# A change to a kernel

A Trainium2 kernel in Tile. Each change is traced through the code before it is run; then its result is given, and at the end why.

## The inputs

From the reference program:

~~~python
D_MODEL = 1024
BATCH = 1
SEQ = 512
DEPTH = 1
CTX_LEN = 256
GRID_W = 64
ROPE_BASE = 10000.0
NORM_EPS = 1e-6
DA_HEADS = 4
DA_QK_DIM = 64
DA_V_DIM = 2 * DA_QK_DIM
DA_WIDTH = DA_HEADS * DA_V_DIM
Q_BLOCK = 128
GLA_HEADS = 4
GLA_K_DIM = 64
GLA_V_DIM = 128
GLA_WIDTH = GLA_HEADS * GLA_V_DIM
GLA_GATE_RANK = 16
GLA_GATE_TAU = 16.0
GLA_CHUNK = 64
MIX_WIDTH = DA_WIDTH + GLA_WIDTH
IN_PROJ_SIZES = (DA_HEADS * 2 * DA_QK_DIM, DA_HEADS * 2 * DA_QK_DIM, DA_WIDTH,
                 GLA_HEADS * GLA_K_DIM, GLA_HEADS * GLA_K_DIM, GLA_WIDTH, GLA_WIDTH,
                 GLA_GATE_RANK, GLA_GATE_RANK)
IN_PROJ_DIM = sum(IN_PROJ_SIZES)
N_GROUPS = 4
EXPERTS_PER_GROUP = 8
N_EXPERTS = N_GROUPS * EXPERTS_PER_GROUP
TOP_K = 2
EXPERT_HIDDEN = 512
DISPATCH_BLOCK = 128
DEPTH_2 = 2
D_FF = 2816
FFN_RES_SCALE = 0.5
A_HEADS = 8
A_HEAD_DIM = 64
A_PATTERNS = ((128, 1), (512, 4), (2048, 16))
A_BLOCK = 128
B_HEADS = 4
B_HEAD_DIM = 128
B_CONV = 4
B_CHUNK = 64
C_GROUPS = 4
def setup_inputs(seed=0):
    out = dict(first_inputs(seed))
    for name, value in second_inputs(seed + 1).items():
        if name != "x":
            out[name + "_2"] = value
    return out
def setup_inputs(seed=0):
    import zlib
    import numpy as np
    out = dict(_drawn_inputs(seed))
    spreads = {}
    factors = {'norm_mix_g': 3.892,
     'da_lambda': 6.947,
     'da_subln_g': 36.155,
     'gla_gate_b': 3.247,
     'gla_norm_g': 8.0,
     'router_group_b': 44.168,
     'router_expert_b': 29.824,
     'odd_conv_b_2': 3.826,
     'odd_d_skip_2': 9.578,
     'norm_ffn_g': 8.0}
    for name, (base, spread) in spreads.items():
        noise = np.random.default_rng([zlib.crc32(name.encode()), seed]).standard_normal(out[name].shape)
        drawn = base * np.exp(spread * noise) if base else spread * noise
        out[name] = jnp.asarray(drawn.astype(out[name].dtype))
    for name, factor in factors.items():
        out[name] = (out[name] * factor).astype(out[name].dtype)
    return out
~~~

## The kernel

This version passes the check below. Parts that the changes do not touch are left out, as marked.

~~~python
from contextlib import ExitStack
import concourse.bass as bass
import concourse.tile as tile
from concourse import mybir
F32 = mybir.dt.float32
F32R = mybir.dt.float32r
I32 = mybir.dt.int32
AF = mybir.ActivationFunctionType
OP = mybir.AluOpType
AX = mybir.AxisListType
PSUM = bass.MemoryType.PSUM
EPS = 1e-6
D = 1024
KD = D // 128
T = 512
NT = T // 128
NCONST = {}
def const_array():
# ... lines 19 to 37 left out
    for k, v in parts.items():
        NCONST[k] = (n, n + v.shape[1])
        n += v.shape[1]
        arrs.append(v.astype(np.float32))
    return np.ascontiguousarray(np.concatenate(arrs, axis=1))
class Env:
    def __init__(self, ctx, tc, cst, wbufs, whbufs, heap):
        self.tc = tc
        self.nc = tc.nc
        self.const = ctx.enter_context(tc.tile_pool(name="const", bufs=1))
        self.dram = ctx.enter_context(tc.tile_pool(name="dram", bufs=1, space=bass.MemoryType.DRAM))
        words = heap * 512 + wbufs * 2048 + whbufs * 1024
        at = (self.nc.sbuf_base + 31) // 32 * 32
        self.nc.alloc_sbuf_tensor("arena", [128, words], F32)
        self.arena = at
# ... lines 53 to 60 left out
        self.free_at = {i: 0 for i in range(heap)}
        self.clock = 0
        self.held = {}
        self.low = heap
        self.zone = 16
        self.tmp = ctx.enter_context(tc.tile_pool(name="tmp", bufs=3))
        self.ps = ctx.enter_context(tc.tile_pool(name="ps", bufs=1, space=PSUM))
        self.banks(mm=range(0, 4), aux=range(4, 8))
        self.cst = self.const.tile([128, cst.shape[1]], F32, name="cst")
# ... lines 70 to 76 left out
    def place(self, name, words, dt, at):
        self.nname += 1
        return self.nc.alloc_sbuf_tensor_at(f"{name}_{self.nname}", [128, words], dt, offset=self.arena + 4 * at).ap()
    def g(self, name, dt=F32, n=1):
        best = None
        for i in range(self.nslot - n + 1):
            if all(i + k in self.free_at for k in range(n)):
                zone = (i < self.zone) != (n >= 4)
                age = (zone, i % min(n, 4) > 0, max(self.free_at[i + k] for k in range(n)))
                if best is None or age < best[0]:
                    best = (age, i)
        assert best is not None, (name, [(v[1], v[3]) for v in self.held.values()])
        i = best[1]
        for k in range(n):
            del self.free_at[i + k]
        self.low = min(self.low, len(self.free_at))
        ap = self.place(name, n * 512, dt, i * 512)
        self.held[id(ap)] = (ap, i, n, name)
        return ap
    def free(self, *aps):
        self.clock += 1
        for ap in aps:
            _, i, n, _ = self.held.pop(id(ap))
            for k in range(n):
                self.free_at[i + k] = self.clock
    def small(self, shape, name, dt=F32, bufs=2):
        return self.tmp.tile(shape, dt, name=name, bufs=bufs)
# ... lines 104 to 119 left out
    def cols(self, name, rows):
        n = rows.shape[0]
        out = self.const.tile([128, n], F32, name=name)
        for r0 in range(0, n, 128):
            m = min(128, n - r0)
            t = self.tmp.tile([128, 128], F32, tag="colr", name="colr", bufs=2)
            self.nc.sync.dma_start(t[:m], rows[r0:r0 + m])
            p = self.aux()
            self.nc.tensor.transpose(p[:, :m], t[:m, :], self.ident[:m, :m])
            self.nc.vector.tensor_copy(out[:, r0:r0 + m], p[:, :m])
        return out
    def banks(self, **sets):
        self.sets = {k: list(v) for k, v in sets.items()}
    def bank(self, which="mm"):
        s = self.sets[which]
        s.append(s.pop(0))
        return self.ps.tile([128, 512], F32, tag=f"b{s[-1]}", name="bank", bufs=1)
    def aux(self):
        return self.bank("aux")
    def split(self, hi, lo, src):
        self.nc.scalar.copy(hi, src)
        self.nc.vector.tensor_tensor(lo, src, hi, op=OP.subtract)
    def more_raw(self, n):
        self.ring = self.himore + self.ring
        for i in range(n):
            ap = self.g("once", n=4)
            self.once.append((self.held[id(ap)][1] * 512, ap))
    def less_raw(self):
        self.ring = [o for o in self.ring if o not in self.himore]
    def used_w(self, *views):
        for v in views:
            for i, (w, ap) in enumerate(self.lent):
                if w is v:
                    self.free(ap)
                    del self.lent[i]
                    break
    def load_w(self, src, kt, w):
# ... lines 157 to 159 left out
        else:
            o = self.ring.pop(0)
            self.ring.append(o)
        v, r = (self.place("raw", kt * w, t, o).rearrange("p (k f) -> p k f", k=kt) for t in (F32, F32R))
        if ap is not None:
            self.lent.append((v, ap))
        self.nc.sync.dma_start(v, src.rearrange("(k p) f -> p k f", p=128))
        return v, r
    def load_split(self, src, kt, w, pw=None):
        v, lov = self.load_w(src, kt, w)
        pieces = {}
        pw = pw or min(w, 128 if kt == 8 else 512)
        pk = min(kt, 1024 // pw)
        for c in range(0, w, pw):
            for k in range(0, kt, pk):
                kn = min(pk, kt - k)
                cn = min(pw, w - c)
                self.hiring.append(self.hiring.pop(0))
                h = self.place("whi", kn * cn, F32R, self.hiring[-1]).rearrange("p (k f) -> p k f", k=kn)
                self.nc.scalar.copy(h, v[:, k:k + kn, c:c + cn])
                self.nc.vector.tensor_tensor(lov[:, k:k + kn, c:c + cn], v[:, k:k + kn, c:c + cn], h,
                                             op=OP.subtract)
                pieces[k // pk, c // pw] = h
        def at(k, c0, c1):
            c = c0 // pw
            return pieces[k // pk, c][:, k % pk, c0 - c * pw:c1 - c * pw], lov[:, k, c0:c1]
        return at
    def mm3(self, out, pairs):
        n = len(pairs)
        for i, (ah, al, bh, bl) in enumerate(pairs):
            self.nc.tensor.matmul(out, ah, bh, start=i == 0, stop=False)
            self.nc.tensor.matmul(out, ah, bl, start=False, stop=False)
            self.nc.tensor.matmul(out, al, bh, start=False, stop=i == n - 1)
    def rstd(self, out, ssum, n, scale=1.0):
        k = 1.0 / (scale * scale)
        self.nc.scalar.activation(out, ssum, AF.Sqrt, bias=self.eps_col(EPS * k), scale=k / n)
        self.nc.vector.reciprocal(out, out)
    def eps_col(self, v):
        if v not in self._eps:
            t = self.const.tile([128, 1], F32, name=f"eps{len(self._eps)}")
# ... lines 200 to 220 left out
    def transpose(self, out, in_):
        self.nc.tensor.transpose(out, in_, self.ident)
    def norm_rows(self, src, gain=None):
        nc = self.nc
        ss = self.tmp.tile([128, 1], F32, name="n_ss")
        rs = self.tmp.tile([128, 1], F32, name="n_rs")
        xn = self.g("xn", n=2)
        nc.scalar.activation(xn, src, AF.Square, accum_out=ss)
        self.rstd(rs, ss, D)
        if gain is None:
            nc.vector.tensor_scalar(xn, src, rs, None, op0=OP.mult)
        else:
            nc.vector.scalar_tensor_tensor(xn, src, rs, gain, op0=OP.mult, op1=OP.mult)
        return xn
    def new_x(self):
        return self.g("xh", F32R, 8), self.g("xl", F32R, 8)
    def norm_to_T(self, src, t, gain, xh, xl):
        nc = self.nc
        xn = self.norm_rows(src, gain)
        xh, xl = (v.rearrange("p (k t) -> p k t", k=KD) for v in (xh, xl))
        tt = slice(t * 128, (t + 1) * 128)
        for q in range(KD // 4):
            kk = slice(q * 4, q * 4 + 4)
# ... lines 244 to 247 left out
            self.split(xh[:, kk, tt], xl[:, kk, tt], pv)
        self.free(xn)
    def add_norm(self, h, y, gain, scale=1.0):
        nc = self.nc
        ss = self.tmp.tile([128, 2], F32, name="a_ss")
        rs = self.tmp.tile([128, 1], F32, name="a_rs")
# ... lines 254 to 265 left out
GROUPS = ((0, 8), (8, 8), (16, 6))
def halves(first):
    return ((0, 256), (256, 512)) if first else ((0, 512),)
def proj_T(E, w, c0, xh, xl, evac, first=False):
    at = E.load_split(w[:, c0:c0 + 256], KD, 256)
    banks = [E.bank(), E.bank()]
    for a, b in halves(first):
        for m in range(2):
            E.mm3(banks[m][:, a:b], [at(k, m * 128, m * 128 + 128) + (xh[:, k, a:b], xl[:, k, a:b])
                                     for k in range(KD)])
    for m in range(2):
        evac(m, banks[m])
def proj_T1(E, w, c0, xh, xl):
    at = E.load_split(w[:, c0:c0 + 128], KD, 128)
    bank = E.bank()
    E.mm3(bank, [at(k, 0, 128) + (xh[:, k, :], xl[:, k, :]) for k in range(KD)])
    return bank
def proj_tok(E, w, c0, xh, xl, evac):
    at = E.load_split(w[:, c0:c0 + 256], KD, 256, pw=256)
    for i in range(NT // 2):
        bank = E.bank()
# ... lines 287 to 290 left out
def conv4(E, bank, col, bias=0.0):
    nc = E.nc
    cv = E.g("cv")
    nc.scalar.activation(cv, bank, AF.Identity, scale=col(3))
    for s in (1, 2, 3):
        nc.vector.scalar_tensor_tensor(cv[:, s:], bank[:, :T - s], col(3 - s), cv[:, s:], op0=OP.mult, op1=OP.add)
    nc.scalar.activation(cv, cv, AF.Silu, bias=bias)
# ... lines 298 to 302 left out
    nc.scalar.activation(t, t, AF.Exp, scale=-1.0)
    nc.scalar.activation(t, t, AF.Ln, bias=E.eps_col(1.0))
    nc.vector.scalar_tensor_tensor(out, x, 0.0, t, op0=OP.max, op1=OP.add)
def ffn(E, xh_, xl_, wg, wu, wd, y, done):
    nc = E.nc
    xh, xl = (t.rearrange("p (k t) -> p k t", k=KD) for t in (xh_, xl_))
    for gi, (k0, kg) in enumerate(GROUPS):
        acts = []
        for cc in range(kg // 2):
            c0 = (k0 + 2 * cc) * 128
            g = E.load_split(wg[:, c0:c0 + 256], KD, 256)
            u = E.load_split(wu[:, c0:c0 + 256], KD, 256)
            banks = [(E.bank(), E.bank()) for m in range(2)]
# ... lines 316 to 330 left out
        last = gi == len(GROUPS) - 1
        if last:
            E.free(xh_, xl_)
        ch = {}
# ... lines 335 to 361 left out
def blk(t, i):
    return t[:, i * 128:(i + 1) * 128]
def tiles4(t):
    return t.rearrange("p (a b) -> p a b", a=4)
class Even:
    def __init__(self, E, a, xh, xl):
        self.E, self.xh_, self.xl_ = E, xh, xl
        self.xh, self.xl = (t.rearrange("p (k t) -> p k t", k=KD) for t in (xh, xl))
        self.w, self.wout = a["even_w_in"], a["even_w_out"]
        self.a = a
    def scalars(self):
        E, nc, a = self.E, self.E.nc, self.a
# ... lines 374 to 376 left out
        bank = proj_T1(E, self.w, 3592 - 128, self.xh, self.xl)
        raw = E.g("raw")
# ... lines 379 to 390 left out
        nc.vector.tensor_tensor(g, g, alog.unsqueeze(1).to_broadcast(sh), op=OP.mult)
# ... lines 392 to 407 left out
        E, nc = self.E, self.E.nc
# ... lines 409 to 418 left out
        E, nc = self.E, self.E.nc
# ... lines 420 to 429 left out
    def prep(self, h, q, k, v):
        E, nc = self.E, self.E.nc
# ... lines 432 to 435 left out
        sc = E.small([128, 3, NT], "dsc", bufs=2)
# ... lines 437 to 524 left out
        E, nc = self.E, self.E.nc
# ... lines 526 to 528 left out
        S = st3(0, 1)
        nc.gpsimd.memset(S, 0.0)
        o = [E.g("od") for i in range(2)]
        po = None
# ... lines 533 to 568 left out
        E, nc = self.E, self.E.nc
# ... lines 570 to 578 left out
        E, nc = self.E, self.E.nc
# ... lines 580 to 607 left out
        E, nc = self.E, self.E.nc
# ... lines 609 to 619 left out
    def attention(self, j, qa, ka, va):
        E, nc = self.E, self.E.nc
        lnc = E.c("lnc")
        for m in range(2):
            pts = []
            for e in range(2):
                es = slice(e * 64, e * 64 + 64)
                b0, b1, b2 = E.aux(), E.aux(), E.aux()
                where = {0: (b0, 0), 1: (b1, 0), 2: (b2, 0), 3: (b1, 384)}
                for qt in range(NT):
# ... lines 630 to 635 left out
                    mx = E.small([128, 1], "d_mx", bufs=4)
                    nc.vector.tensor_reduce(mx, p, axis=AX.X, op=OP.max, negate=True)
                    den = E.small([128, 1], "d_den", bufs=4)
# ... lines 639 to 652 left out
            for jt in range(NT):
                for e in range(2):
                    c0 = (jt % 2) * 256 + (2 * m + e) * 64
# ... lines 656 to 664 left out
        E = self.E
# ... lines 666 to 684 left out
def out_proj(E, w, o, y, done):
    ch = [E.load_split(w[k * 128:(k + 2) * 128, :], 2, D, pw=512) for k in range(0, 8, 2)]
# ... lines 687 to 701 left out
class Odd:
    def __init__(self, E, a, xh, xl):
        self.E, self.xh_, self.xl_ = E, xh, xl
        self.xh, self.xl = (t.rearrange("p (k t) -> p k t", k=KD) for t in (xh, xl))
        self.a, self.w = a, a["odd_w_in"]
    def scalars(self):
        E, nc, a = self.E, self.E.nc, self.a
# ... lines 709 to 720 left out
        bank = proj_T1(E, self.w, 5152 - 128, self.xh, self.xl)
        raw = E.g("raw")
# ... lines 723 to 732 left out
        nc.scalar.activation(av, av, AF.Exp, scale=-1.0)
        nc.scalar.activation(av, av, AF.Ln, bias=E.eps_col(1.0))
        nc.vector.scalar_tensor_tensor(self.dt, x, 0.0, av, op0=OP.max, op1=OP.add)
        nc.vector.tensor_tensor(av, self.dt, alog.unsqueeze(1).to_broadcast(sh), op=OP.mult)
# ... lines 737 to 756 left out
        bank = proj_T1(self.E, self.w, c0, self.xh, self.xl)
        return conv4(self.E, bank, lambda k: cw[:, k * 24 + i:k * 24 + i + 1], cb[:, i:i + 1])
    def group_BC(self, g):
        E, nc = self.E, self.E.nc
# ... lines 761 to 775 left out
        E, nc = self.E, self.E.nc
# ... lines 777 to 797 left out
    def quad(self, q, BC, x, z, y):
        E, nc = self.E, self.E.nc
# ... lines 800 to 804 left out
        S = None
        sring = E.g("ostate")
        sr = [sring[:, 0:256], sring[:, 256:512]]
        for i in range(2):
# ... lines 809 to 839 left out
            for a in range(2):
# ... lines 841 to 848 left out
                if t < NT - 1:
# ... lines 850 to 859 left out
                    S = Sn
# ... lines 861 to 876 left out
    def group_out(self, g, y, acc, done):
        E, nc = self.E, self.E.nc
        gw = E.g("gw")
        src = self.a["odd_out_norm_w"]
        nc.sync.dma_start(gw, bass.AP(tensor=src.tensor, offset=src.offset + g * 512, ap=[[0, 128], [1, 512]]))
        w = self.a["odd_w_out"]
        ch = [E.load_split(w[g * 512:(g + 1) * 512, c * 512:(c + 1) * 512], 4, 512) for c in range(2)]
        for t in range(NT):
# ... lines 885 to 895 left out
            E.split(oh, ol, p)
            for c in range(2):
                pb = E.bank()
                E.mm3(pb, [(blk(oh, k), blk(ol, k)) + ch[c](k, 0, 512) for k in range(4)])
                if g == 0:
                    acc[t, c] = E.g("y")
                    nc.scalar.copy(acc[t, c], pb)
# ... lines 903 to 909 left out
        E = self.E
# ... lines 911 to 930 left out
L = 256
LC = L // 128
def rope_tables():
# ... lines 934 to 936 left out
    t = np.arange(T)
# ... lines 938 to 941 left out
    return np.ascontiguousarray(np.concatenate([np.cos(ang), np.sin(ang) * sign], axis=1).astype(np.float32))
class Mixer1:
    def __init__(self, E, a):
        self.E, self.a, self.w = E, a, a["w_in"]
    def mod_start(self):
        E, nc, a = self.E, self.E.nc, self.a
        t = E.g("crow")
        nc.sync.dma_start(t[0:8, 0:128], a["c"].rearrange("a (k p) -> (a k) p", p=128))
        nc.sync.dma_start(t[8:16, 0:128], a["c_ctx"].rearrange("(k p) -> k p", p=128))
        p = E.aux()
        nc.tensor.transpose(p[:, 0:16], t[:16, 0:128], E.ident[:16, :16])
        E.free(t)
        self.sT = E.const.tile([128, KD, 32], F32, name="sT")
# ... lines 955 to 960 stand in the diff
        E, nc = self.E, self.E.nc
        bank = E.bank()
        for k in range(KD):
            w, _ = E.load_w(self.a["w_ada"][k * 128:(k + 1) * 128, r * 2048:(r + 1) * 2048], 1, 2048)
            for j in range(4):
                nc.tensor.matmul(bank[32 * j:32 * j + 32, :], self.sT[:, k, :], w[:, 0, j * 512:(j + 1) * 512],
                                 start=k == 0, stop=k == KD - 1)
        m = E.g("modrow")
        nc.scalar.copy(m, bank)
        p = E.aux()
        for b in range(4):
            E.transpose(blk(p, b), blk(m, b))
        for row in range(2):
            src = p.rearrange("p (b j x) -> p j b x", b=4, j=4)[:, :, :, row]
            nc.vector.tensor_tensor(self.mc[:, r * 16:(r + 1) * 16, row].rearrange("p (j b) -> p j b", j=4), src,
                                    self.bada[:, r * 16:(r + 1) * 16].rearrange("p (j b) -> p j b", j=4), op=OP.add)
        return m
    def gate_rows(self, m, r, j0):
        E, nc = self.E, self.E.nc
        gt = E.g("gt", n=2)
        src = self.a["b_ada"]
        nc.sync.dma_start(gt, bass.AP(tensor=src.tensor, offset=src.offset + r * 2048 + j0 * 512,
                                      ap=[[0, 128], [1, 1024]]))
        for i in range(2):
            j = j0 + i
            p = E.aux()
# ... lines 987 to 1023 stand in the diff
                bank = E.bank()
                E.mm3(bank, [at(k, *ms) + (self.xh[:, k, :], self.xl[:, k, :]) for k in range(KD)])
                lat(m, bank)
            if ctx is not None:
                bank = E.bank()
                E.mm3(bank[:, :L], [at(k, *ms) + (self.ch[:, k, :], self.cl[:, k, :]) for k in range(KD)])
                ctx(m, bank[:, :L])
    def proj_tok(self, c0, func, ctx):
        E = self.E
        at = E.load_split(self.w[:, c0:c0 + 256], KD, 256, pw=256)
        for i in range(3 if ctx else 2):
            xh, xl = (self.ch, self.cl) if i == 2 else (self.xh, self.xl)
            bank = E.bank()
            for j in range(2):
                t = j if i == 2 else 2 * i + j
                tt = slice(t * 128, (t + 1) * 128)
                E.mm3(bank[:, j * 256:(j + 1) * 256], [(xh[:, k, tt], xl[:, k, tt]) + at(k, 0, 256)
                                                       for k in range(KD)])
            func(i, bank)
    def copy_to(self, dst, name, func=None):
        E = self.E
        def f(i, bank):
            t = E.g(name)
            if func is None:
                E.nc.scalar.copy(t[:, :bank.shape[1]], bank)
            else:
                E.nc.scalar.activation(t, bank, func)
            dst.append(t)
# ... lines 1052 to 1058 stand in the diff
            nc.sync.dma_start(self.w2[96 + 16 * d:112 + 16 * d, d * 256:(d + 1) * 256], a["gla_gate_w2"][d])
# ... lines 1060 to 1067 stand in the diff
        self.gv = []
        for j in range(2):
            v = []
            self.proj_tok(2048 + j * 256, self.copy_to(v, "gv"), True)
            self.gv.append(v)
        def qevac(m, bank):
            t = E.g("gq")
            nc.scalar.mul(t, bank, 0.125)
            self.ql.append(t)
        self.proj_T(1536, 256, qevac, None)
    def gv_at(self, tile, h):
        i, j = (2, tile) if tile < LC else divmod(tile - LC, 2)
        return self.gv[h // 2][i][:, j * 256 + (h % 2) * 128:j * 256 + (h % 2) * 128 + 128]
    def gla_dir(self, d, o):
        E, nc = self.E, self.E.nc
        NA = LC + NT
        tri = E.c("bup" if d == 0 else "blo")
        gs = []
        for i in range(NA // 2):
            p = E.aux()
            for j in range(2):
                t = 2 * i + j
                nc.tensor.matmul(p[:, j * 256:(j + 1) * 256], self.lr[96:128, t * 128:(t + 1) * 128],
                                 self.w2[96:128, d * 256:(d + 1) * 256], start=True, stop=True)
            x, l = E.g("gx"), E.g("gl")
            nc.vector.tensor_tensor(x.rearrange("p (a f) -> p a f", a=2), p.rearrange("p (a f) -> p a f", a=2),
                                    self.gb[:, d * 256:(d + 1) * 256].unsqueeze(1).to_broadcast([128, 2, 256]), op=OP.add)
            nc.scalar.activation(l, x, AF.Abs)
            nc.scalar.activation(l, l, AF.Exp, scale=-1.0)
            nc.scalar.activation(l, l, AF.Ln, bias=E.eps_col(1.0))
            nc.vector.scalar_tensor_tensor(x, x, 0.0, l, op0=OP.min, op1=OP.subtract)
            E.free(l)
            gs.append(x)
        ebl = E.small([128, 2, 12], "ebl")
        edge = 63 if d == 0 else 0
        for ft in range(2):
            sc = []
            banks = []
            for part, n, t0 in ((0, LC, 0), (1, NT, LC)):
                p = E.aux()
                for t in range(n):
                    tt = t0 + t
                    c0 = (tt % 2) * 256 + ft * 128
                    nc.tensor.matmul(blk(p, t), gs[tt // 2][:, c0:c0 + 128], tri, start=True, stop=True)
                banks.append((p, n * 128, part))
            last = E.small([128, 12], "blast")
            kt = E.g("kend", n=2)
            for p, w, part in banks:
                nch = w // 64
                c0 = 0 if part == 0 else 4
                bv = p[:, :w].rearrange("p (c i) -> p c i", i=64)
                nc.vector.tensor_scalar(last[:, c0:c0 + nch], bv[:, :, edge], 1.0 / 16, None, op0=OP.mult)
                ke = E.g("ke")
                kev = ke[:, :w].rearrange("p (c i) -> p c i", i=64)
                nc.vector.scalar_tensor_tensor(kev, bv, -1.0 / 16, last[:, c0:c0 + nch].unsqueeze(2).to_broadcast(
                    [128, nch, 64]), op0=OP.mult, op1=OP.add)
                nc.scalar.activation(ke[:, :w], ke[:, :w], AF.Exp)
                src = self.kc[:, ft * L:(ft + 1) * L] if part == 0 else self.kl[ft]
                nc.gpsimd.tensor_tensor(ke[:, :w], ke[:, :w], src, op=OP.mult)
# ... lines 1127 to 1129 left out
                o0 = 0 if part == 0 else L
                nc.scalar.copy(kt[:, o0:o0 + w], pt[:, :w])
                E.free(ke)
                if part == 1:
# ... lines 1134 to 1139 left out
                    for e in range(2):
                        es = slice(e * 64, e * 64 + 64)
                        ps = E.aux()
# ... lines 1143 to 1153 left out
    def gla_states(self, d, ft, kt, ebl, qd, sc, o):
        E, nc = self.E, self.E.nc
# ... lines 1156 to 1158 left out
        S = blk(gst, 3)
        nc.gpsimd.memset(S, 0.0)
        for i in range(0, 11, 4):
            ps = (E.aux(), E.aux())
            steps = range(i, min(i + 4, 11))
            for i2 in steps:
                c = order[i2]
                t, r = c // 2, (c % 2) * 64
                rs = slice(r, r + 64)
                for e in range(2):
                    es = slice(e * 64, e * 64 + 64)
                    nc.tensor.matmul(blk(ps[c % 2], (i2 - i) // 2)[es, :], kt[rs, t * 128 + e * 64:t * 128 + e * 64 + 64],
                                     self.gv_at(t, 2 * ft + e)[rs, :], start=True, stop=True)
            for i2 in steps:
# ... lines 1173 to 1179 left out
                S = Sn
        E.free(kt, gst)
        for e in range(2):
            es = slice(e * 64, e * 64 + 64)
            p = E.aux()
            for t in range(NT):
                nc.tensor.matmul(blk(p, t), blk(sc[e], t), self.gv_at(LC + t, 2 * ft + e), start=True, stop=False)
                for r in range(2):
                    rs = slice(r * 64, r * 64 + 64)
# ... lines 1189 to 1197 left out
        E.free(qd, hs, *sc)
    def gla_finish(self, o):
        E, nc, a = self.E, self.E.nc, self.a
        gr = []
        for j in range(2):
            z = []
            self.proj_tok(2560 + j * 256, self.copy_to(z, "gr", AF.Silu), False)
            gr.append(z)
        gcol = self.gcols[:, 1:2]
        oh = []
        for h in range(4):
            ss = E.small([128, 4], "g_ss")
            sq = E.g("sq")
            nc.gpsimd.tensor_tensor(sq, o[h], o[h], op=OP.mult)
            nc.vector.tensor_reduce(ss, tiles4(sq), axis=AX.X, op=OP.add)
            E.free(sq)
            E.rstd(ss, ss, 128)
            nc.vector.tensor_tensor(tiles4(o[h]), tiles4(o[h]), ss.unsqueeze(2).to_broadcast([128, 4, 128]), op=OP.mult)
# ... lines 1216 to 1223 left out
            oh.append(self.scaled_split(p, gcol, "goh"))
# ... lines 1225 to 1227 left out
    def scaled_split(self, p, gcol, name):
        E, nc = self.E, self.E.nc
        hi, lo = E.g(name, F32R), E.g(name, F32R)
        nc.scalar.mul(hi, p, gcol)
        nc.vector.scalar_tensor_tensor(lo, p, gcol, hi.bitcast(F32), op0=OP.mult, op1=OP.subtract)
        return hi, lo
    def lam_setup(self):
        E, nc, a = self.E, self.E.nc, self.a
        t = E.g("lam")
        src = a["da_lambda"]
        nc.sync.dma_start(t[:, 0:256], bass.AP(tensor=src.tensor, offset=src.offset, ap=[[0, 128], [1, 256]]))
# ... lines 1239 to 1241 left out
        s = E.const.tile([128, 4], F32, name="lams")
        nc.vector.tensor_reduce(s[:, 0:2], pr, axis=AX.X, op=OP.add)
        nc.scalar.activation(s[:, 0:2], s[:, 0:2], AF.Exp)
        nc.vector.tensor_tensor(s[:, 2:3], s[:, 1:2], s[:, 0:1], op=OP.subtract)
        nc.vector.tensor_scalar(s[:, 3:4], s[:, 2:3], -0.2, None, op0=OP.add)
        self.nlam = s[:, 3:4]
# ... lines 1248 to 1252 left out
        nc.tensor.transpose(p[:, 0:2], g[:2, 0:128], E.ident[:2, :2])
        E.free(g)
        self.gcols = E.const.tile([128, 2], F32, name="gcols")
        nc.vector.tensor_scalar(self.gcols[:, 0:1], p[:, 0:1], 0.8, None, op0=OP.mult)
        nc.vector.tensor_copy(self.gcols[:, 1:2], p[:, 1:2])
# ... lines 1258 to 1341 stand in the diff
        nc.vector.tensor_tensor(ss, ss, r0s, op=OP.mult)
# ... lines 1343 to 1349 stand in the diff
        return self.scaled_split(p, self.gcols[:, 0:1], "doh")
# ... lines 1351 to 1360 stand in the diff
        self.gla_dir(1, o)
        E.free(self.lr, self.w2, self.gb, *self.kl, self.kc, *self.ql)
        for v in self.gv:
            E.free(*v)
        self.da_kv()
        goh = self.gla_finish(o)
        m = self.mod_round(1)
        gt = self.gate_rows(m, 1, 0)
        E.free(m)
        self.da_q()
        E.free(self.xh_, self.xl_)
# ... lines 1372 to 1381 stand in the diff
        for t in range(NT):
            tt = slice(t * 128, (t + 1) * 128)
            h = E.g("h", n=2)
            nc.sync.dma_start(h, a["x"][0][tt, :])
            ops = [(hi[:, tt], lo[:, tt]) for hi, lo in doh + goh]
            for c in range(2):
                cs = slice(c * 512, c * 512 + 512)
                p = E.bank()
                E.mm3(p, [ops[k] + ch[k // 2](k % 2, c * 512, c * 512 + 512) for k in range(8)])
# ... lines 1391 to 1394 left out
            x1.append(h)
        for u in doh + goh:
# ... lines 1397 to 1401 left out
class Moe:
    ONCE = 4
    def __init__(self, E, a, mc, gate):
        self.E, self.a, self.mc, self.gate = E, a, mc, gate
    def bcast_rows(self, name, cols):
        E, nc = self.E, self.E.nc
        p = E.aux()
        for t in range(NT):
            nc.tensor.matmul(blk(p, t), cols[:, t:t + 1].to_broadcast([128, 128]), E.ident, start=True, stop=True)
        r = E.g(name)
        nc.scalar.copy(r, p)
        return r
    def first_hot(self, out, x, mx, n, iota, tag):
        E, nc = self.E, self.E.nc
        sh = [128, NT, n]
        v = self.cut(sh)
        mn = self.cut([128, NT])
        nc.vector.tensor_tensor(v, x, mx.unsqueeze(2).to_broadcast(sh), op=OP.is_equal)
        nc.vector.tensor_tensor(v, v, iota.unsqueeze(1).to_broadcast(sh), op=OP.mult)
        nc.vector.tensor_reduce(mn, v, axis=AX.X, op=OP.min)
        nc.vector.tensor_tensor(out, v, mn.unsqueeze(2).to_broadcast(sh), op=OP.is_equal)
    def prepare(self, h):
        E, nc, a = self.E, self.E.nc, self.a
        E.zone = 24
        E.more_raw(self.ONCE)
        gn = E.cols("gffn", a["norm_ffn_g"].rearrange("a (k p) -> (a k) p", p=128))
        self.A = E.const.tile([128, KD], F32, name="ffA")
        nc.vector.tensor_scalar(self.A, self.mc[:, 32:40, 0], 1.0, None, op0=OP.add)
        nc.vector.tensor_tensor(self.A, self.A, gn, op=OP.mult)
        self.B = self.mc[:, 24:32, 0]
        wr = E.g("wr")
        wrv = wr[:, 0:36 * KD].rearrange("p (k n) -> p k n", k=KD)
# ... lines 1434 to 1436 left out
        for src, c0, n in ((a["router_group_b"], 0, 4), (a["router_expert_b"], 4, 32)):
            nc.sync.dma_start(br[:, c0:c0 + n], bass.AP(tensor=src.tensor, offset=src.offset, ap=[[0, 128], [1, n]]))
        self.xh, self.xl = [], []
# ... lines 1440 to 1442 left out
        for t in range(NT):
# ... lines 1444 to 1449 left out
            for q in range(2):
# ... lines 1451 to 1454 left out
                for j in range(4):
                    k = 4 * q + j
                    nc.scalar.activation(hT[:, k * 128:(k + 1) * 128], blk(p, j), AF.Identity,
                                         scale=self.A[:, k:k + 1], bias=self.B[:, k:k + 1])
# ... lines 1459 to 1467 left out
    def route(self, lg):
        E, nc = self.E, self.E.nc
# ... lines 1470 to 1474 left out
        nc.vector.tensor_reduce(gm, glog, axis=AX.X, op=OP.max)
        ge = sm("ge", 4)
        nc.vector.tensor_tensor(ge, glog, gm.unsqueeze(2).to_broadcast([128, NT, 4]), op=OP.subtract)
        nc.scalar.activation(ge, ge, AF.Exp)
        nc.vector.tensor_reduce(gs, ge, axis=AX.X, op=OP.add)
# ... lines 1480 to 1483 left out
        nc.vector.tensor_tensor(sel, elog, og.unsqueeze(3).to_broadcast([128, NT, 4, 8]), op=OP.mult)
        es = sm("es", 8)
        nc.vector.tensor_reduce(es, sel.rearrange("p t g e -> p t e g"), axis=AX.X, op=OP.add)
        m1, m2 = sm("m1"), sm("m2")
        nc.vector.tensor_reduce(m1, es, axis=AX.X, op=OP.max)
# ... lines 1489 to 1491 left out
        nc.vector.tensor_reduce(m2, es, axis=AX.X, op=OP.max)
# ... lines 1493 to 1531 left out
        self.before = self.cut([128, 32])
# ... lines 1533 to 1537 left out
        for i in range(2):
            r, e, b = sm(f"r{i}"), sm(f"e{i}"), sm(f"b{i}")
            for dst, row in ((r, None), (e, io32), (b, self.before)):
                src = rank if row is None else row.unsqueeze(1).to_broadcast(sh)
# ... lines 1542 to 1558 left out
    def gather(self, slots, offset, width):
        E, nc = self.E, self.E.nc
# ... lines 1561 to 1563 left out
        for t, oh in enumerate(ohs):
            f = E.g("hotf")
            sc = E.small([128, 2], "hsc", bufs=4)
# ... lines 1567 to 1576 left out
        for k in range(KD):
# ... lines 1578 to 1582 left out
            nc.scalar.activation(xv[:, k, :width], p[:, :width], AF.Identity, scale=self.A[:, k:k + 1],
                                 bias=self.B[:, k:k + 1])
        E.free(hots)
        return xe, xv
    def scatter_hot(self, srow, col):
        E, nc = self.E, self.E.nc
        j, c = E.g("cj"), E.g("comb", F32R)
        ws = E.small([128, 2], "ws", bufs=4)
        for i in range(2):
            nc.vector.scalar_tensor_tensor(j, srow[i], col, self.wrow[i], op0=OP.is_equal, op1=OP.mult,
                                           accum_out=ws[:, i:i + 1])
# ... lines 1594 to 1598 left out
    def pair(self, e0, xv, s0):
        E, nc, a = self.E, self.E.nc, self.a
        half = lambda e: slice(e * 64, e * 64 + 64)
        pg, pu = E.bank(), E.bank()
        for nm, bank in (("expert_w_gate", pg), ("expert_w_up", pu)):
# ... lines 1604 to 1621 left out
        po = [E.bank(), E.bank()]
# ... lines 1623 to 1634 left out
        E, nc = self.E, self.E.nc
# ... lines 1636 to 1645 left out
        E, nc = self.E, self.E.nc
# ... lines 1647 to 1656 left out
    def overflow(self, h):
        E, nc, a = self.E, self.E.nc, self.a
# ... lines 1659 to 1668 left out
        with self.E.tc.For_i(0, n, 1):
# ... lines 1670 to 1694 left out
            po = [E.bank(), E.bank()]
# ... lines 1696 to 1720 left out
        E, nc = self.E, self.E.nc
# ... lines 1722 to 1754 left out
        E = Env(ctx, tc, a["cst"], 5, 8, HEAP)
# ... lines 1756 to 1772 left out
        def sub(run, gi, scale, nxt, before=None):
# ... lines 1774 to 1816 left out
~~~

## The check

Each version is built for the chip and then run in the instruction-level simulator with its race detector on. The run must end, and the outputs must be finite and agree with the reference within bounds. A version can fail by a data race, a semaphore race, a deadlock, NaN or inf, wrong values, a read of memory that it has not written, or a refusal by the build. The simulator fills memory that was never written with NaN and refuses most reads of bytes that still belong to an earlier tile. Tile gives a tile its slot at its first write; tiles of one tag take their slots in the order in which the code first writes them, while other ready work may be reordered; a deadlock over slots is found when the kernel is built. The race detector takes semaphore waits and drains, with what follows from them, as order. Queue order serves between TensorE's matmuls and transposes, except in the row-tile case below; on another engine it does not order a compute instruction's write after an earlier compute instruction's read, whatever the distance. It also counts as data races, when nothing orders them, two engines on one PSUM bank and 32-partition quadrant, reads included; two matmuls from different row tiles of one tiling mode into one bank and quadrant; and two Pool instructions in which different Q7 cores both read or both write the same 16 partitions, the cores being counted from each operand's start partition. A wait on an engine's compute instruction covers its earlier compute instructions. Most reads of SBUF or PSUM bytes last written under another tensor's name are refused, padding included.

## Change 1, to the kernel above

~~~diff
--- before.py
+++ after.py
@@ -955,6 +955,7 @@
         nc.gpsimd.memset(self.sT, 0.0)
         nc.scalar.activation(self.sT[:, :, 0:2], p[:, 0:16].rearrange("p (a k) -> p k a", a=2), AF.Silu)
         self.bada = E.cols("bada", a["b_ada"].rearrange("a (i p) -> (a i) p", p=128))
+        self.gmix = E.cols("gmix", a["norm_mix_g"].rearrange("a (k p) -> (a k) p", p=128))
         self.mc = E.const.tile([128, 48, 2], F32, name="mc")
         self.rows = {}
     def mod_round(self, r):
@@ -987,37 +988,45 @@
             nc.tensor.matmul(p, E.c("sel0")[32 * j:32 * j + 32, :], m[32 * j:32 * j + 32, :], start=True, stop=True)
             nc.vector.tensor_tensor(gt[:, i * 512:(i + 1) * 512], gt[:, i * 512:(i + 1) * 512], p, op=OP.add)
         return gt
-    def inputs(self):
+    def inputs_start(self):
         E, nc, a = self.E, self.E.nc, self.a
         self.xh_, self.xl_ = E.new_x()
         self.xh, self.xl = (t.rearrange("p (k t) -> p k t", k=KD) for t in (self.xh_, self.xl_))
         self.ch_, self.cl_ = E.g("ch", F32R, 4), E.g("cl", F32R, 4)
         self.ch, self.cl = (t.rearrange("p (k t) -> p k t", k=KD) for t in (self.ch_, self.cl_))
-        gn = E.cols("gmix", a["norm_mix_g"].rearrange("a (k p) -> (a k) p", p=128))
-        sc = E.const.tile([128, KD, 2], F32, name="msc")
-        nc.vector.tensor_scalar(sc, self.mc[:, 8:16, :], 1.0, None, op0=OP.add)
-        nc.vector.tensor_tensor(sc, sc, gn.unsqueeze(2).to_broadcast([128, KD, 2]), op=OP.mult)
-        for row, src, n, xh, xl in ((1, a["ctx"][0], LC, self.ch, self.cl), (0, a["x"][0], NT, self.xh, self.xl)):
+        self.raw = []
+        for src, n in ((a["ctx"][0], LC), (a["x"][0], NT)):
             xn = []
             for t in range(n):
                 s = E.g("xin", n=2)
                 nc.sync.dma_start(s, src[t * 128:(t + 1) * 128, :])
                 xn.append(E.norm_rows(s))
                 E.free(s)
+            w = n * 128
+            raw = E.g("xraw", n=KD * n // 4)
+            self.raw.append(raw)
             for k in range(KD):
                 p = E.aux()
                 for t in range(n):
                     E.transpose(blk(p, t), xn[t][:, k * 128:(k + 1) * 128])
-                f = E.g("xf")
-                w = n * 128
-                nc.scalar.activation(f[:, :w], p[:, :w], AF.Identity, scale=sc[:, k, row:row + 1],
-                                     bias=self.mc[:, k, row:row + 1])
-                E.split(xh[:, k, :], xl[:, k, :], f[:, :w])
-                E.free(f)
+                (nc.vector.tensor_copy if k % 2 else nc.scalar.copy)(raw[:, k * w:(k + 1) * w], p[:, :w])
             E.free(*xn)
-    def proj_T(self, c0, ncol, lat, ctx):
+    def inputs_mod(self):
+        E, nc = self.E, self.E.nc
+        sc = E.const.tile([128, KD, 2], F32, name="msc")
+        nc.vector.tensor_scalar(sc, self.mc[:, 8:16, :], 1.0, None, op0=OP.add)
+        nc.vector.tensor_tensor(sc, sc, self.gmix.unsqueeze(2).to_broadcast([128, KD, 2]), op=OP.mult)
+        for k in range(KD):
+            for row, raw, n, xh, xl in ((0, self.raw[1], NT, self.xh, self.xl), (1, self.raw[0], LC, self.ch, self.cl)):
+                f = raw[:, k * n * 128:(k + 1) * n * 128]
+                scale, bias = sc[:, k, row:row + 1], self.mc[:, k, row:row + 1]
+                nc.scalar.activation(xh[:, k, :], f, AF.Identity, scale=scale, bias=bias)
+                nc.vector.tensor_scalar(f, f, scale, bias, op0=OP.mult, op1=OP.add)
+                nc.vector.tensor_tensor(xl[:, k, :], f, xh[:, k, :].bitcast(F32), op=OP.subtract)
+        E.free(*self.raw)
+    def proj_T(self, c0, ncol, lat, ctx, at=None):
         E = self.E
-        at = E.load_split(self.w[:, c0:c0 + ncol], KD, ncol)
+        at = at or E.load_split(self.w[:, c0:c0 + ncol], KD, ncol)
         for m in range(ncol // 128):
             ms = (m * 128, m * 128 + 128)
             if lat is not None:
@@ -1052,7 +1061,6 @@
         return f
     def gla_proj(self):
         E, nc, a = self.E, self.E.nc, self.a
-        self.lr = E.g("lr", n=2)
         self.w2 = E.g("w2")
         nc.gpsimd.memset(self.w2[96:128, :], 0.0)
         for d in range(2):
@@ -1060,8 +1068,9 @@
         self.gb = E.g("gateb")
         src = a["gla_gate_b"]
         nc.sync.dma_start(self.gb, bass.AP(tensor=src.tensor, offset=src.offset, ap=[[0, 128], [1, 512]]))
+        self.lr = E.g("lr", n=2)
         self.proj_T(3104 - 128, 128, lambda m, b: nc.scalar.copy(self.lr[:, L:L + T], b),
-                    lambda m, b: nc.scalar.copy(self.lr[:, 0:L], b))
+                    lambda m, b: nc.scalar.copy(self.lr[:, 0:L], b), self.wlr)
         self.kl, self.kc, self.ql = [], E.g("gkc"), []
         self.proj_T(1792, 256, self.copy_to(self.kl, "gk"),
                     lambda m, b: nc.scalar.copy(self.kc[:, m * L:(m + 1) * L], b))
@@ -1258,84 +1267,102 @@
     def rope(self, dst):
         E, nc = self.E, self.E.nc
         def f(m, bank):
-            x, y = E.g("rx"), E.g("ry")
+            x, y = dst(m), E.g("ry")
             nc.vector.stream_shuffle(y, bank, [i ^ 16 for i in range(32)])
             nc.vector.tensor_tensor(x, bank, self.cs[:, 0:T], op=OP.mult)
             nc.gpsimd.tensor_tensor(y, y, self.cs[:, T:2 * T], op=OP.mult)
             nc.gpsimd.tensor_tensor(x, x, y, op=OP.add)
             E.free(y)
-            dst.append(x)
         return f
     def da_kv(self):
         E, nc = self.E, self.E.nc
         self.cs = E.g("cs", n=2)
         nc.sync.dma_start(self.cs, self.a["rope"])
-        self.dk, self.dkc, self.dv = [], [], []
+        self.dk, self.dv = [], []
         for j in range(2):
-            kc = E.g("dkc")
-            self.dkc.append(kc)
-            self.proj_T(512 + j * 256, 256, self.rope(self.dk), lambda m, b: nc.scalar.copy(kc[:, m * L:(m + 1) * L], b))
+            kk = E.g("dk", n=3)
+            self.dk.append(kk)
+            self.proj_T(512 + j * 256, 256, self.rope(lambda m: kk[:, m * (T + L):m * (T + L) + T]),
+                        lambda m, b: nc.scalar.copy(kk[:, m * (T + L) + T:(m + 1) * (T + L)], b))
         for j in range(2):
             v = []
             self.proj_tok(1024 + j * 256, self.copy_to(v, "dv"), True)
             self.dv.append(v)
         E.free(self.ch_, self.cl_)
     def da_q(self):
-        self.dq = []
+        self.dq = [self.E.g("dq") for h in range(4)]
         for j in range(2):
-            self.proj_T(j * 256, 256, self.rope(self.dq), None)
+            self.proj_T(j * 256, 256, self.rope(lambda m: self.dq[2 * j + m]), None)
         self.E.free(self.cs)
     def dv_at(self, tile, h):
         i, j = (2, tile) if tile < LC else divmod(tile - LC, 2)
         return self.dv[h // 2][i][:, j * 256 + (h % 2) * 128:j * 256 + (h % 2) * 128 + 128]
+    def da_start(self):
+        E, nc = self.E, self.E.nc
+        zero = E.g("zero")
+        nc.gpsimd.memset(zero, 0.0)
+        self.qm = [[[E.g("qm", F32R) for part in range(2)] for m in range(2)] for s in range(2)]
+        for s in self.qm:
+            for m in range(2):
+                for u in s[m]:
+                    o = slice(64 - m * 64, 128 - m * 64)
+                    nc.gpsimd.tensor_copy(u[o, :], zero[o, :])
+        E.free(zero)
     def da_head(self, h):
         E, nc = self.E, self.E.nc
-        po = E.bank()
-        r0s = E.small([128, NT], "r0s")
-        kc = self.dkc[h // 2][:, (h % 2) * L:(h % 2 + 1) * L]
+        n = T + L
+        qm = self.qm[h % 2]
+        for m in range(2):
+            es = slice(m * 64, m * 64 + 64)
+            nc.scalar.copy(qm[m][0][es, :], self.dq[h][es, :])
+            nc.vector.tensor_tensor(qm[m][1][es, :], self.dq[h][es, :], qm[m][0][es, :].bitcast(F32), op=OP.subtract)
+        kr = self.dk[h // 2][:, (h % 2) * n:(h % 2 + 1) * n]
+        kk = E.g("khl", F32R, 3)
+        kh, kl = kk[:, 0:n], kk[:, n:2 * n]
+        nc.scalar.copy(kh, kr)
+        nc.gpsimd.tensor_tensor(kl, kr, kh.bitcast(F32), op=OP.subtract)
+        o = E.g("do")
+        rs = E.small([128, NT, 2], "da_rs")
         for qt in range(NT):
-            ps, dens = [], []
+            lat, ctx = (E.bank("S"), E.bank("S")), E.bank("S")
             for m in range(2):
-                es = slice(m * 64, m * 64 + 64)
-                b0, b1 = E.aux(), E.aux()
-                q = blk(self.dq[h], qt)[es, :]
-                nc.tensor.matmul(b0[:, :L], q, kc[es, :], start=True, stop=True)
-                nc.tensor.matmul(b1, q, self.dk[h][es, :], start=True, stop=True)
-                mx = E.small([128, 2], "a_mx", bufs=4)
-                nc.vector.tensor_reduce(mx[:, 0:1], b0[:, :L], axis=AX.X, op=OP.max)
-                nc.vector.tensor_reduce(mx[:, 1:2], b1, axis=AX.X, op=OP.max)
-                mn = E.small([128, 1], "a_mn", bufs=4)
-                nc.vector.tensor_scalar(mn, mx[:, 0:1], mx[:, 1:2], -0.125, op0=OP.max, op1=OP.mult)
-                p = E.g("p", n=2)
-                den = E.small([128, 2], "a_den", bufs=4)
-                nc.scalar.activation(p[:, :L], b0[:, :L], AF.Exp, bias=mn, scale=0.125, accum_out=den[:, 0:1])
-                nc.scalar.activation(p[:, L:L + T], b1, AF.Exp, bias=mn, scale=0.125, accum_out=den[:, 1:2])
-                nc.vector.tensor_tensor(den[:, 0:1], den[:, 0:1], den[:, 1:2], op=OP.add)
-                ps.append(p)
-                dens.append(den)
+                qh, ql = (blk(u, qt) for u in qm[m])
+                E.mm3(lat[m], [(qh, ql, kh[:, 0:T], kl[:, 0:T])])
+                E.mm3(ctx[:, m * L:(m + 1) * L], [(qh, ql, kh[:, T:n], kl[:, T:n])])
+            mx = E.small([128, 4], "a_mx", bufs=4)
+            for m in range(2):
+                nc.vector.tensor_reduce(mx[:, m:m + 1], lat[m], axis=AX.X, op=OP.max)
+            nc.vector.tensor_reduce(mx[:, 2:4], ctx.rearrange("p (m l) -> p m l", m=2), axis=AX.X, op=OP.max)
+            nc.vector.tensor_tensor(mx[:, 0:2], mx[:, 0:2], mx[:, 2:4], op=OP.max)
+            nc.vector.tensor_scalar(mx[:, 0:2], mx[:, 0:2], -0.125, None, op0=OP.mult)
+            p = E.g("p", n=3)
+            den = E.small([128, 4], "a_den", bufs=4)
+            for m in range(2):
+                for i, src in ((0, lat[m]), (1, ctx[:, m * L:(m + 1) * L])):
+                    nc.scalar.activation(p[:, m * n + i * T:m * n + (T, n)[i]], src, AF.Exp, bias=mx[:, m:m + 1],
+                                         scale=0.125, accum_out=den[:, 2 * i + m:2 * i + m + 1])
+            nc.vector.tensor_tensor(den[:, 0:2], den[:, 0:2], den[:, 2:4], op=OP.add)
+            nc.vector.reciprocal(rs[:, qt, :], den[:, 0:2])
             f = E.small([128, 1], "a_f", bufs=4)
-            nc.vector.reciprocal(f, dens[1][:, 0:1])
-            nc.vector.tensor_scalar(f, f, dens[0][:, 0:1], self.nlam, op0=OP.mult, op1=OP.mult)
-            nc.vector.reciprocal(r0s[:, qt:qt + 1], dens[0][:, 0:1])
-            n = L + T
-            nc.vector.scalar_tensor_tensor(ps[0][:, :n], ps[1][:, :n], f, ps[0][:, :n], op0=OP.mult, op1=OP.add)
-            E.free(ps[1])
-            t0, t1 = E.aux(), E.aux()
-            for t in range(LC + NT):
-                dst = blk(t0, t) if t < 4 else blk(t1, t - 4)
-                E.transpose(dst, blk(ps[0], t))
-            E.free(ps[0])
+            nc.vector.tensor_scalar(f, rs[:, qt, 1:2], den[:, 0:1], self.nlam, op0=OP.mult, op1=OP.mult)
+            nc.vector.scalar_tensor_tensor(p[:, 0:n], p[:, n:2 * n], f, p[:, 0:n], op0=OP.mult, op1=OP.add)
+            t0, t1 = E.bank("T"), E.bank("T")
+            for t in range(6):
+                E.transpose(blk(t0, t) if t < 4 else blk(t1, t - 4), blk(p, t))
+            E.free(p)
             at = E.g("at", n=2)
             nc.scalar.copy(at[:, 0:512], t0)
-            nc.vector.tensor_copy(at[:, 512:768], t1[:, 0:256])
-            for t in range(LC + NT):
-                nc.tensor.matmul(blk(po, qt), blk(at, t), self.dv_at(t, h), start=t == 0, stop=t == LC + NT - 1)
+            nc.scalar.copy(at[:, 512:768], t1[:, 0:256])
+            po = blk(t1, 2)
+            for t in range(6):
+                nc.tensor.matmul(po, blk(at, t), self.dv_at((t + LC) % 6, h), start=t == 0, stop=t == 5)
             E.free(at)
-        o = E.g("do")
-        nc.vector.tensor_copy(o, po)
+            nc.vector.tensor_copy(blk(o, qt), po)
+        E.free(kk)
         sq = E.g("sq")
         nc.gpsimd.tensor_tensor(sq, o, o, op=OP.mult)
         ss = E.small([128, NT], "d_ss")
+        r0s = rs[:, :, 0]
         nc.vector.tensor_reduce(ss, tiles4(sq), axis=AX.X, op=OP.add)
         E.free(sq)
         nc.vector.tensor_tensor(ss, ss, r0s, op=OP.mult)
@@ -1343,7 +1370,7 @@
         E.rstd(ss, ss, 128)
         nc.vector.tensor_tensor(ss, ss, r0s, op=OP.mult)
         nc.vector.tensor_tensor(tiles4(o), tiles4(o), ss.unsqueeze(2).to_broadcast([128, 4, 128]), op=OP.mult)
-        p = E.aux()
+        p = E.bank("T")
         for t in range(NT):
             E.transpose(blk(p, t), blk(o, t))
         E.free(o)
@@ -1351,10 +1378,12 @@
     def run(self):
         E, nc, a = self.E, self.E.nc, self.a
         self.mod_start()
-        m = self.mod_round(0)
-        E.free(m)
+        self.inputs_start()
+        self.wlr = E.load_split(self.w[:, 3104 - 128:3104], KD, 128)
+        E.free(self.mod_round(0))
+        self.inputs_mod()
         self.lam_setup()
-        self.inputs()
+        E.banks(mm=range(0, 3), aux=range(3, 8))
         self.gla_proj()
         o = []
         self.gla_dir(0, o)
@@ -1372,10 +1401,16 @@
         m = self.mod_round(2)
         self.gt2 = self.gate_rows(m, 2, 2)
         E.free(m)
-        doh = [self.da_head(h) for h in range(4)]
-        E.free(*self.dk, *self.dkc, *self.dq)
-        for v in self.dv:
-            E.free(*v)
+        E.banks(S=range(0, 6), T=range(6, 8))
+        self.da_start()
+        doh = []
+        for h in range(4):
+            doh.append(self.da_head(h))
+            E.free(self.dq[h])
+            if h % 2:
+                E.free(self.dk[h // 2], *self.dv[h // 2])
+        E.free(*[u for s in self.qm for m in s for u in m])
+        E.banks(mm=range(0, 4), aux=range(4, 8))
         w = a["w_out"]
         ch = [E.load_split(w[k * 128:(k + 2) * 128, :], 2, D, pw=512) for k in range(0, 8, 2)]
         x1 = []
~~~

### Trace

1. Hunks in order.
- `mod_start`: `gmix` load moved here (const pool, tag `colr`, one aux bank).
- `inputs` split into `inputs_start` (new heap `xraw`, 4 and 8 slots) and `inputs_mod` (`xh`, `xl`, `ch`, `cl` written from `xraw`); `proj_T` accepts a ready `at`.
- `gla_proj`: `lr` allocated later; first projection uses `self.wlr`.
- `rope` writes into `dst(m)`; `dk` becomes 3-slot tiles of latent plus context keys; `dq` preallocated.
- New `da_start`: eight F32R `qm` tiles, half zeroed by gpsimd.
- `da_head`: `khl`, `mm3` scores, bank sets S and T, `p` of 3 slots, `po` inside `t1`.
- `run`: `wlr` loaded before `mod_round(0)`; bank sets 0-2/3-7, then 0-5/6-7, then 0-3/4-7; frees per head.

2. Does `wlr` survive `mod_round(0)`? `load_split(self.w[:, 2976:3104], KD, 128)` calls `load_w`, whose printed branch does `o = self.ring.pop(0); self.ring.append(o)`. The raw tensor takes 8 x 128 = 1024 words at offset `o`. The DMA fills `v`, the scalar copy fills `h` in a `hiring` slot (pw = 128, pk = 8, one piece), and `lov[...] = v - h` is written into the ring slot under its own name, since `place` numbers each tensor. `at` returns `lov[:, k, c0:c1]` as the low operand.

3. Ring size. `Env(ctx, tc, a["cst"], 5, 8, HEAP)` gives `wbufs` = 5, and `words` reserves `wbufs * 2048`, so five slots of 2048 words. The lines that build `ring` (53 to 60) are left out. `more_raw` does `self.ring = self.himore + self.ring` only in `Moe.prepare`, after this mixer. Even with the `whbufs` area counted in, 8 x 1024 words give at most four more slots, and some of it must serve `hiring`, which `wlr` itself uses.

4. `mod_round(0)` by hand. `for k in range(KD)` calls `E.load_w(..., 1, 2048)` eight times, each a full 2048-word slot. Name the slot of `wlr` A; the ring after it is B, C, D, E, A. k=0 takes B, k=1 C, k=2 D, k=3 E, k=4 takes A, k=5 B, k=6 C, k=7 D. At k=4, `self.nc.sync.dma_start(v, ...)` writes 2048 words of `w_ada` rows 512 to 639 over slot A, covering the 1024 words of `lov`. Any ring of eight or fewer slots wraps onto A in this loop.

5. Could `wlr` avoid the ring? The other branch of `load_w` (157 to 159) is left out. The printed `self.once` list is filled by `more_raw` alone, and `lent` entries are released by `used_w`, which `load_split` never calls. Nothing printed puts an entry in `once` before `Moe.prepare`, so the printed lines lead to the ring.

6. The read. `gla_proj` passes `self.wlr` to `proj_T`; `at or E.load_split(...)` keeps it, and no reload happens. `mm3` issues `matmul(out, ah, bh)`, `matmul(out, ah, bl)`, then `matmul(out, al, bh)` with `al = lov[:, 0, 0:128]`. `ah` lies in the `hiring` slot; between the load and this use only `load_w`, `cols`, `inputs_mod` and the printed part of `lam_setup` run, none rotating `hiring`, so `ah` is intact. `al` is different: in code order its bytes were last written by the k=4 DMA under another `raw_N` name. Reordering cannot help, because this matmul needs `xh`, which needs `mc`, which needs all eight k of `mod_round(0)`, k=4 included. The check refuses most reads of bytes last written under another tensor's name. The third matmul of the first projection therefore reads foreign bytes on every schedule.

7. Is the k=4 DMA itself a race against the vector write of `lov`? It reuses a slot as every ring wrap does; slots of the ring alias by address, and how Tile orders aliases is not printed. The wrap comes at the fifth load here, and the overwrite follows the `lov` write in code order as a write after write on the same range. The printed lines give no sign of a missing edge particular to this hunk.

8. What runs before that read. `gmix`: `cols` with n = 8 transposes `t[:8]` into `p[:, :8]` and copies it to a const tile, written before `inputs_mod` reads it. `xraw`: `KD * n // 4` gives 4 slots (2048 words = 8 x 256) and 8 slots (8 x 512); `raw[:, k*w:(k+1)*w]` ends at 2048 and 4096. Each `p` is read by one engine only, scalar for even k, vector for odd. Heap use peaks at 16 + 8 + 4 + 8 + 8 (`xn`) = 44 slots plus one `xin`; `HEAP` is not printed, so the total cannot be formed.

9. `inputs_mod`. Scalar reads `f` into `xh[:, k, :]`, then vector overwrites `f` in place: a write after read across engines on one named tensor, which Tile tracks. Both pointer scalars are F32. `xl = f - xh.bitcast(F32)` has the form of `scaled_split`, with both inputs starting at partition 0. `mc[:, 0:16]` is written by round 0, which precedes it in `run`.

10. `da_kv`, `da_q`. `kk` holds 1536 words; m=1 writes 768:1280 and 1280:1536. The lambdas run inside the same `j` trip, so late binding is harmless. `rope` gpsimd operands are SBUF, all from partition 0.

11. `da_start`. For m=0, `o` = 64:128; for m=1, 0:64; `da_head` writes the complement `es`, so all 128 partitions of `qm` are written. Cores count from each operand's start: the memset writes `zero[64:80]` from core 4, a write, while copies read. Copies with `o` = 0:64 and 64:128 touch disjoint partitions, and equal slices use equal cores. `qm` plus `khl` add 11 heap slots; whether `g` finds them depends on the unprinted `HEAP`.

12. `da_head` banks. Each qt takes three of six S banks and both T banks. `ctx` holds two groups in columns 0:256 and 256:512; the first group finishes before the second `start`, which clears bits and not data, per the Trainium skill page "PSUM — Partial Sum Buffer". `po = blk(t1, 2)` is columns 256:384, fed by `at`, whose last copy reads `t1[:, 0:256]`; Tile serializes engines on one bank within a tile. `p` blocks 0 to 3 are latent, and `(t + LC) % 6` gives 2, 3, 4, 5, 0, 1, matching `dv_at`. `den` columns: latent 0, 1, context 2, 3. `f` = `den0/den1 * nlam`, unchanged in meaning.

13. Weighing. One fault is certain on every schedule: the low half of `wlr` is overwritten at k=4 of `mod_round(0)` and read afterwards in `gla_proj`. A heap refusal at build would come earlier but cannot be shown from printed lines. The forecast is a refused read of another tensor's bytes at the third matmul of the first GLA projection.

Verdict before the run: it reads memory that it has not written, or goes out of bounds (chance of passing: 5 in 100).

### Result

The version read memory that it had not written, or went out of bounds.

~~~text
RuntimeError: Attempt to read data for sbuf tensor raw_21_232 (id: 47) accessed memory that's potentially conflicting with
  - raw_31_266 (line 79, 
~~~

## Trying a fix

Steps 4 and 6 found it. Tiles named in order from `crow` as 1 make `raw_21` the F32R `lov` of `wlr`, `whi` 22, and `raw_31` the F32 view of k=4, confirming five slots. The message is cut inside the second entry. The repair must load `wlr` after round 0's eight ring turns.

~~~diff
--- before.py
+++ after.py
@@ -1380,6 +1380,6 @@
         self.mod_start()
         self.inputs_start()
+        E.free(self.mod_round(0))
         self.wlr = E.load_split(self.w[:, 3104 - 128:3104], KD, 128)
-        E.free(self.mod_round(0))
         self.inputs_mod()
         self.lam_setup()
~~~

After the swap no printed line between the `wlr` load and the first projection takes a ring or `hiring` slot, so both halves keep their bytes. The load still stands ahead of `inputs_mod`, and the early `inputs_start` stays. Heap calls keep their order, and the failing version had already passed the build. The remaining risk is a later fault that this one hid, in `da_start`, the new `da_head` banks or the left-out lines; the traced regions there look sound. Chance of passing: 82 in 100.

The patched version passed the check.

The pass confirms that loading `wlr` after round 0 removes the refused read; the patched version was not run on a chip. It cures the fault and gives up the load and split ahead of round 0. The names rest on a likely zero start of `nname`, in left-out lines. The message is cut inside the only conflict that it lists, `raw_31`; it shows no second one. "The repair must load `wlr` after" is too strong: a buffer outside the ring would also keep `lov`.

## Why change 1 failed

The deciding rule is the checker's: most reads of bytes last written under another tensor's name are refused, this matmul's among them. In the passing kernel `proj_T` called `load_split` directly before its matmuls, so the ring had not wrapped onto `lov` before they read it. By the code a chip would be harmed too (not run): `w_ada` values would replace the low half and corrupt `lr`.

The trace in hindsight. Steps 4 and 6 decided it.

Step 6 is false in "only `load_w`, `cols`, `inputs_mod` and the printed part of `lam_setup` run". Both printed `cols` calls of this mixer precede the load, while the rest of `mod_round` and the opening of `gla_proj` do run between. None of those printed lines rotates `hiring`.

Step 8 is false in "44 slots plus one `xin`". `E.free(s)` precedes the 8-slot `xraw`, so that sum is 44 without it.

Step 11 is incomplete in "a write, while copies read". Each copy with `o` = 64:128 also writes partitions 64 to 79, from core 0, where the memset writes them from core 4. The copy reads bytes of `zero` that the memset wrote, a dependency that Tile tracks, and the patched version passed with both.

Steps 3, 5 and 7 rested on left-out lines. The message supports five slots and the ring branch. The failing version reached the simulator, so the heap doubts of steps 8, 11 and 13 are closed. The patched version passed, so no second fault lay behind the first in this check.

To carry over. When a weight load is hoisted earlier and its buffer comes from a hand-rotated ring, count the loads between it and its last read against the ring length. Do this for each ring the load draws from, here `ring` and `hiring`.
